# A change to a kernel

A Trainium2 kernel in raw Bass. Each change is traced through the code before it is run; then its result is given, and at the end why.

## The inputs

From the reference program:

~~~python
D_MODEL = 1024
BATCH = 1
SEQ = 1024
DEPTH = 1
MEM_LEN = 256
MIX_WIDTH = D_MODEL
GDN_HEADS = 4
GDN_HEAD_DIM = 128
GDN_WIDTH = GDN_HEADS * GDN_HEAD_DIM
CFM_WIDTH = MIX_WIDTH - GDN_WIDTH
GDN_SHORT_CONV = 4
CHUNK = 64
CFM_KERNEL = 31
XATTN_HEADS = 4
XATTN_HEAD_DIM = D_MODEL // XATTN_HEADS
D_FF = 2816
FFN_CONV = 3
EPS = 1e-6
IN_COLS = 4 * GDN_WIDTH + 2 * GDN_HEADS + 2 * CFM_WIDTH
HG_HEADS = 8
HG_DK = 128
HG_DV = D_MODEL // HG_HEADS
HG_CHUNK = 64
RET_HEADS = 8
RET_DV = D_MODEL // RET_HEADS
RET_DK = RET_DV // 2
RET_CHUNK = 128
ROPE_BASE = 10000.0
HG_Q = HG_HEADS * HG_DK
HG_V = HG_HEADS * HG_DV
RET_Q = RET_HEADS * RET_DK
RET_V = RET_HEADS * RET_DV
SPLITS = [HG_Q, HG_Q, HG_V, HG_V, RET_Q, RET_Q, RET_V, RET_V, D_MODEL, D_MODEL]
D_IN = sum(SPLITS)
_drawn_inputs = setup_inputs
def setup_inputs(seed=0):
    out = dict(first_inputs(seed))
    for name, value in second_inputs(seed + 1).items():
        if name != "x":
            out[name + "_2"] = value
    return out
def setup_inputs(seed=0):
    import zlib
    import numpy as np
    out = dict(_drawn_inputs(seed))
    spreads = {}
    factors = {'cfm_ln_b': 4.79,
     'ffn_conv_b': 4.028,
     'norm_g_2': 7.528,
     'b_ada_2': 7.663,
     'hg_lb_logits_2': 8.0,
     'hg_norm_g_2': 8.0,
     'ret_norm_g_2': 8.0}
    for name, (base, spread) in spreads.items():
        noise = np.random.default_rng([zlib.crc32(name.encode()), seed]).standard_normal(out[name].shape)
        drawn = base * np.exp(spread * noise) if base else spread * noise
        out[name] = __import__('jax').numpy.asarray(drawn.astype(out[name].dtype))
    for name, factor in factors.items():
        out[name] = (out[name] * factor).astype(out[name].dtype)
    return out
~~~

## The kernel

This version passes the check below. Parts that the changes do not touch are left out, as marked.

~~~python
from contextlib import ExitStack
import numpy as np
import concourse.bass as bass
from concourse import mybir
F32 = mybir.dt.float32
F32R = mybir.dt.float32r
I32 = mybir.dt.int32
ACT = mybir.ActivationFunctionType
ALU = mybir.AluOpType
AX_X = mybir.AxisListType.X
P = 128
D = 1024
T = 1024
NT = T // P
NK = D // P
MEM = 256
NM = MEM // P
STRIP = 2048
SC = STRIP // NK
HALF = STRIP // 2
WC = 2 * SC
EPS = 1e-6
GH, GD = 4, 128
GW = GH * GD
CW = D - GW
CT = CW // P
CTAPS = 31
# ... lines 28 to 33 left out
LEVELS = 7
HH = 8
RDK = 64
N_K, N_V = D // SC, D // SC
N_CFM = 2 * CW // SC
N_GATE = GW // WC
N_QKV = 3 * GW // SC
N_AB = 1
N_OUT = D // WC
N_Q = D // SC
N_FFN = 3 * FG
N_ADA = 3 * D // SC
N_HT = 2 * D // SC
# ... lines 47 to 62 stand in the diff
        _ring, _since = RINGS[_name], len(SLOT)
    for _ in range(_n):
        RAW_AT.append(sum(HALVES))
        HALVES.append(4 if _name in WIDE else 2)
        PART_AT.append(None if _name in UNSPLIT else len(SLOT))
        for _ in range(0 if _name in UNSPLIT else HALVES[-1]):
# ... lines 69 to 76 left out
    def __init__(self, sem, names, ahead=1, base=0):
        self.sem, self.names, self.n, self.ahead = sem, names.split(), len(names.split()), ahead
# ... lines 79 to 88 left out
def after(eng, steps, name, rnd, back=0):
    eng.wait_ge(steps.sem, steps.at(name, rnd) - back * steps.n)
# ... lines 91 to 93 left out
def build(nc, d, out):
    ctx = ExitStack()
    with ctx:
        base = (nc.sbuf_base + 63) // 64 * 64
        top = {"at": base}
        def place(name, shape, dt=F32, at=None):
            at = top if at is None else at
            size = int(np.prod(shape[1:])) * 4
            t = nc.alloc_sbuf_tensor_at(name, shape, dt, offset=at["at"])
            at["at"] += (size + 63) // 64 * 64
            return t
        def sem(name):
            return ctx.enter_context(nc.semaphore(name))
        def scratch(name, shape):
            return nc.dram_tensor(name, shape, F32, kind="Internal").ap()
        ident = place("ident", [P, P])
        ones = place("ones", [P, P])
        spare_at = top["at"]
        upto = place("upto", [P, P])
        low_masks = place("low_masks", [P, LEVELS, P])
# ... lines 114 to 122 left out
        w_raw = place("w_raw", [P, STRIP])
        w_hi = [place(f"w_hi{s}", [P, HALF], F32R) for s in range(4)]
        w_lo = [place(f"w_lo{s}", [P, HALF], F32R) for s in range(4)]
        act_hi_at = top["at"]
        act_hi = place("act_hi", [P, NK, T], F32R)
        act_lo = place("act_lo", [P, NK, T], F32R)
        ab_at = top["at"]
        ab = place("ab", [P, NT, 2 * GH])
        ada_c = place("ada_c", [P, NK])
        kT_at = top["at"]
        kT = place("kT", [P, NK, MEM])
        v_rows = place("v_rows", [P, MEM // P, D])
# ... lines 135 to 141 left out
        pp = [ctx.enter_context(nc.psum_tensor(f"pp{i}", [P, 1024], F32)) for i in range(4)]
        def bank(b):
            return pp[b // 2][:, (b % 2) * 512:(b % 2) * 512 + 512]
# ... lines 145 to 147 left out
        hT_s = scratch("hT_s", [3, D, T])
        z_s = scratch("z_s", [T, ZW])
        mod_s = scratch("mod_s", [1, 3 * D])
        w_loaded = [sem(f"w_loaded{h}") for h in range(2)]
# ... lines 152 to 158 stand in the diff
        def full(t):
            return t[tuple(slice(None) for _ in t.shape)]
# ... lines 161 to 163 left out
        def mixed(x, l, pair=None):
            sz, whole = 1 << l, x[:, :, :]
            first, pairs = (0, 2) if pair is None else (pair, 1)
# ... lines 167 to 169 left out
        def halves_ready(j, n):
            return RAW_AT[j] + n + 2
        def weights_ready(pe, j):
            pe.wait_ge(w_ready, halves_ready(j, HALVES[j]))
# ... lines 174 to 187 left out
        def product_T(pe, j, mt, dst, n=T, frees=True, acts=None, cols=P):
            hn = min(n, 512)
            high, low = acts or (act_hi, act_lo)
# ... lines 191 to 203 left out
        def product_rows(pe, j, t, dst, n=WC, first=False, final=False, acts=None, ks=range(NK)):
            high, low = acts or (act_hi, act_lo)
            per = NK // HALVES[j]
            for k in ks:
                if first and k % per == 0:
                    pe.wait_ge(w_ready, halves_ready(j, k // per + 1))
                for a, w in ((high, w_hi), (high, w_lo), (low, w_hi)):
                    last = pe.matmul(dst, a[:, k, t * P:(t + 1) * P], columns(w, j, k, 0, n),
                                     start=(k == 0 and a is high and w is w_hi), stop=(k == NK - 1 and a is low))
                    if first and k == 0 and a is high and w is w_hi:
                        begin(last)
                if final and k % per == per - 1 and k < NK - 1:
                    release(last)
            return last
# ... lines 218 to 280 left out
            def load(self, act, t):
                s = t % self.slots
                act.dma_start(self.x[s][:, :], self.src[t * P:(t + 1) * P, :]).then_inc(norm_loaded[s], 16)
# ... lines 284 to 289 left out
            def first(self, act, t):
                F = self.F
                F.done(act.activation(self.sq[:, :], self.y[:, t, :], ACT.Square, accum_out=self.small[:, t, 0:1]), "ssy")
                after(act, F, "ssy", t)
                F.done(act.activation(self.small[:, t, 1:2], self.small[:, t, 0:1], ACT.Sqrt, bias=EPS, scale=1.0 / D), "rty")
# ... lines 295 to 311 left out
            def turn(self, pe, t):
                after(pe, self.N, self.unit(), t)
                prior(pe, self.L, "lo1", t - 2)
                for k in range(NK):
                    last = pe.transpose(bank(self.pairs(t)[k // 4])[:, (k % 4) * P:(k % 4 + 1) * P], self.xn[t % 2][:, k * P:(k + 1) * P], ident[:, :])
                self.T.done(last, "turned")
# ... lines 318 to 335 left out
                N.done(dve.scalar_tensor_tensor(xn, self.y[:, t, :], self.small[:, t, 5:6], self.gx[:, :], ALU.mult, ALU.mult), "xn")
# ... lines 337 to 339 left out
            def low(self, dve, t):
                for i in range(2):
                    after(dve, self.H, f"hi{i}", t)
                    self.L.done(dve.tensor_tensor(self.part(act_lo, t, i), self.turned(t, i), self.part(act_hi, t, i).bitcast(F32), ALU.subtract), f"lo{i}")
# ... lines 344 to 350 left out
        def product_half(pe, j, mt, dst, h, frees=False):
            for k in range(NK):
                for w, a in ((w_hi, act_hi), (w_hi, act_lo), (w_lo, act_hi)):
                    last = pe.matmul(dst, columns(w, j, k, mt * P, P), a[:, k, h * 512:(h + 1) * 512],
                                     start=(k == 0 and w is w_hi and a is act_hi), stop=(k == NK - 1 and w is w_lo))
                    if frees:
                        begin(last)
                        frees = False
            return last
        class ProductNorm(Stage):
            barrier = False
            HT = NT // 2
# ... lines 363 to 390 left out
            def act(self, act):
                R, HT = self.norm, self.HT
                R.load_gains(act)
                def keep(k):
                    half, s, i = k // (N_OUT * HT), k // HT % N_OUT, k % HT
                    after(act, self.made, "made", k)
                    self.kept.done(act.activation(self.y[:, half * HT + i, s * WC:(s + 1) * WC], bank(2 * (k % 4)), ACT.Copy), "kept")
# ... lines 398 to 448 left out
        class Queries(Stage):
# ... lines 450 to 466 left out
            def act(self, act):
                R = self.prev.norm
                def keep(j):
                    h, m = j // NK, j % NK
                    after(act, self.pes, "q", j)
                    if h == 0:
                        after(act, R.N, "xn", m)
                        R.stored(act, m)
                    self.acts.done(act.activation(self.qT[:, m, h * 512:(h + 1) * 512], bank(2 * (j % 4)), ACT.Copy), "kept")
# ... lines 476 to 481 left out
        def taps(dve, V, name, rnd, dst, src, w, n, bias=None):
            for j in range(n):
# ... lines 484 to 489 left out
                else:
                    after(dve, V, f"{name}{j - 1}", rnd)
# ... lines 492 to 601 stand in the diff
                    after(dve, A, f"rt{u}", 0)
                    V.done(dve.reciprocal(self.small[:, u, 2:3], self.small[:, u, 1:2]), f"r{u}")
# ... lines 604 to 621 stand in the diff
            def __init__(self):
                super().__init__("mixin")
# ... lines 624 to 637 left out
                self.made = sem("mixin_made")
                self.params, self.ada = sem("mixin_params"), sem("mixin_ada")
                self.an = Steps(sem("mixin_act"), names(["sig0", "src0", "sig1", "sig2", "src1", "sig3", "abt", "abr", "ab0", "ab1"] + [f"silu{r}" for r in range(5)] + ["src2"]
                                                        + [f"silu{r}" for r in range(5, 12)] + ["src3"] + [f"gate{h}" for h in range(self.GATES)]), 0)
                self.glus = Steps(sem("mixin_glu"), names(f"glu{c}" for c in range(CT)), 0)
                self.longs = Steps(sem("mixin_long"), names(f"tap{c}.{j}" for c in range(CT) for j in range(CTAPS)), 0)
                self.shorts = Steps(sem("mixin_short"), names(f"tap{r}.{j}" for r in range(12) for j in range(GTAPS)), 0)
                self.stored = [sem(f"mixin_stored{s}") for s in range(2)]
                self.gate_stored = [sem(f"mixin_gate_stored{s}") for s in range(2)]
            GATES = NT
            GATE_BANKS = (0, 1, 0, 1, 5, 0, 1, 5)
            AB = 2 * CT
            def dst(self, job):
                return pp[job % 3]
# ... lines 652 to 681 left out
            def act(self, act):
# ... lines 683 to 701 left out
                act.wait_ge(self.ada, 16)
                act.activation(ada_c[:, :], self.cc[:, :], ACT.Silu)
                act.wait_ge(self.made, self.AB + 1)
# ... lines 705 to 707 left out
                act.wait_ge(self.made, self.AB + 3)
                turned = self.dst(self.AB)[:, 0:NT * 4 * GH].rearrange("p (t back ab h) -> p t back ab h", t=NT, back=2, ab=2)
                for back in range(2):
                    half = slice(2 * back, 2 * back + 2)
                    A.done(act.activation(ab[:, :, :].rearrange("p t (ab h) -> p t ab h", ab=2)[:, :, :, half], turned[:, :, back, :, half], ACT.Copy), f"ab{back}")
                for r in range(12):
# ... lines 714 to 725 left out
                    if r == 8:
                        self.delta.first_exps(act)
                    if r == 11:
# ... lines 729 to 739 stand in the diff
                        if job >= 3:
                            after(pe, self.glus, f"glu{(job - 3) // 2}", 0)
                        weights_ready(pe, strip + k)
# ... lines 743 to 749 left out
                for r in range(12):
                    j, job = FIRST_STRIP["qkv"] + r // 2, self.rows_of(r)
# ... lines 752 to 812 left out
        def recip_sqrt_refine(dve, A, V, name, rnd, m, y, tmp, extra=1.0):
# ... lines 814 to 821 left out
        class DeltaRule(Stage):
            barrier = False
            def __init__(self, src):
# ... lines 825 to 828 left out
                self.ps = Steps(sem("gdn_p_pe"), "rows ss gb kk kq ct", 0)
# ... lines 830 to 835 left out
                self.oa = Steps(sem("gdn_o_act"), "nwT vn osq on_ln on_y hi", 0)
                self.ov = Steps(sem("gdn_o_dve"), "gg oss om " + recip_sqrt_steps("on") + " oy on og s0 s1 s2 s3 lo", 0)
                self.fs = Steps(sem("gdn_cfm_pe"), "sum sumsq", 0)
# ... lines 839 to 844 stand in the diff
                b = self.buf
                self.ln = src.ln
                self.at["at"] = src.kept + 64
# ... lines 848 to 861 left out
                high, low, late = {"at": act_hi_at + 4 * T * 4}, {"at": act_hi_at + (NK + 4) * T * 4}, {"at": late_at}
# ... lines 863 to 885 left out
                self.loaded, self.gate_loaded = [sem(f"gdn_qkv_loaded{s}") for s in range(2)], [sem(f"gdn_gate_loaded{s}") for s in range(2)]
# ... lines 887 to 893 left out
            def made(self, pe):
                after(pe, self.ov, "lo", NT - 1)
                pe.wait_ge(self.last_dve, 2)
            A_, B_, K_, V_, G_, O1, O2, F_ = range(8)
# ... lines 898 to 907 left out
            def mixed(self, x, l):
# ... lines 909 to 915 stand in the diff
            def by_pair(self, x):
                return x.rearrange("p t (a h) -> p t a h", a=2)
            def sums(self):
# ... lines 919 to 924 stand in the diff
                act.dma_start(self.gn[:, :], d["gdn_norm_g"].broadcast_to((P, GD))).then_inc(self.params, 16)
                act.dma_start(self.bc[:, :], d["ada_cols"]).then_inc(self.params, 16)
            def first_exps(self, act):
# ... lines 928 to 935 left out
                act.activation(sm[:, 2], ab[:, :, GH:2 * GH], ACT.Exp, scale=-1.0).then_inc(self.prep_act, 1)
# ... lines 937 to 962 left out
            def act(self, act):
                P_, I_, O_, F = self.pa, self.ia, self.oa, self.fa
                def load(t):
                    act.dma_start(self.qkv[t % 2][:, :, :], qkvT_s.rearrange("(m p) n -> p m n", p=P)[:, :, t * P:(t + 1) * P]).then_inc(self.loaded[t % 2], 16)
# ... lines 967 to 990 left out
                for r in range(-1, NT + 2):
# ... lines 992 to 1052 left out
                    if state:
                        after(act, self.os, "o", o)
                        O_.done(act.activation(self.osq[:, :, :], self.four(self.O2), ACT.Square), "osq")
                        if o == NT - 1:
# ... lines 1057 to 1062 stand in the diff
                        after(act, O_, "on_ln", o)
# ... lines 1064 to 1080 left out
                    if o == NT - 1:
                        act.wait_ge(self.ada_turned, 1)
                        act.activation(self.mr[:, :], bank(self.F_)[0:3 * NK, 0:P], ACT.Copy).then_inc(self.ada_turned, 1)
# ... lines 1084 to 1094 left out
            def pe(self, pe):
# ... lines 1096 to 1099 left out
                def sums():
# ... lines 1101 to 1103 left out
                    for a, part in enumerate((upto, self.down)):
# ... lines 1105 to 1115 stand in the diff
                        pe.wait_ge(w_loaded[half], (RAW_AT[strip] // 2 + 1) * 16)
                    for m in range(2):
                        for k in range(NK):
                            c = k * SC + m * P
                            last = pe.matmul(bank(self.K_)[:, m:m + 1], w_raw[:, c:c + P], ada_c[:, k:k + 1], start=(k == 0), stop=(k == NK - 1))
                            if m == 1 and k == NK // 2 - 1:
                                last.then_inc(w_ready, 1)
                    last.then_inc(w_ready, 1)
# ... lines 1124 to 1146 left out
                for r in range(-1, NT + 2):
                    p, i, o = r + 1, r, r - 1
                    prep, inv, state = p < NT, 0 <= i < NT, 0 <= o < NT
# ... lines 1150 to 1155 stand in the diff
                    if r == 0:
                        after(pe, self.src.an, f"gate{self.src.GATES - 1}", 0)
                    if prep:
                        pe.wait_ge(self.loaded[p % 2], 16 * (p // 2 + 1))
# ... lines 1160 to 1179 left out
                    if o == NT - 1:
                        pe.wait_ge(self.ada_kept, N_ADA + 1)
                        pe.transpose(bank(self.F_)[0:3 * NK, 0:P], self.mc[:, :], ident[:, :]).then_inc(self.ada_turned, 1)
                    if state:
                        after(pe, self.iv, "u6", o)
                        prior(pe, self.ov, "on", o - 1)
                        for h, dst in enumerate(self.heads(self.O2)):
                            last = pe.matmul(dst, self.kbeg[o % 2][:, h, :], self.U[o % 2][:, self.of(h), :], start=True, stop=True)
# ... lines 1188 to 1193 stand in the diff
                            last = pe.matmul(dst, self.gtb[:, h, :], (upto if h < 2 else self.down)[:, :], start=True, stop=True)
# ... lines 1195 to 1198 left out
                    if state:
                        after(pe, self.oa, "nwT", o)
                        prior(pe, self.ov, "lo", o - 1)
                        for h, dst in enumerate(self.heads(self.O1)):
                            pe.matmul(dst, self.U[o % 2][:, self.of(h), :], self.vb[o % 2][:, h, :], start=True, stop=False)
                            last = pe.matmul(dst, self.nwT[:, h, :], self.S[:, h, :], start=False, stop=True)
# ... lines 1205 to 1210 stand in the diff
                            last = pe.matmul(dst, q[:, GH + h, :], q[:, GH + h, :], start=True, stop=True)
                        PP.done(last, "kk")
# ... lines 1213 to 1218 stand in the diff
                            last = pe.matmul(dst, q[:, GH + h, :], q[:, h, :], start=True, stop=True)
                        PP.done(last, "kq")
# ... lines 1221 to 1226 stand in the diff
                            pe.matmul(dst, self.qeT[o % 2][:, h, :], self.S[:, h, :], start=True, stop=False)
                            last = pe.matmul(dst, self.at_[o % 2][:, h, :], self.vn[:, h, :], start=False, stop=True)
# ... lines 1229 to 1237 left out
                    if state and o < NT - 1:
                        for h, dst in enumerate(self.heads(self.O1)):
                            last = pe.matmul(dst, self.kdec[o % 3][:, h, :], self.vn[:, h, :], start=True, stop=True)
# ... lines 1241 to 1248 stand in the diff
                        y(i, 5)
                    if inv:
# ... lines 1251 to 1256 stand in the diff
                        self.fs.done(last, "sum")
# ... lines 1258 to 1275 left out
            def dve(self, dve):
# ... lines 1277 to 1281 left out
                def sums():
# ... lines 1283 to 1287 left out
                    step(dve, dve.tensor_scalar(self.neg[:, 0, :], upto[:, :], -1.0, 1e30, ALU.add, ALU.mult), wait=False)
# ... lines 1289 to 1307 left out
                        compact(i, l + 1)
# ... lines 1309 to 1315 stand in the diff
                        dve.wait_ge(self.ada_kept, N_ADA)
# ... lines 1317 to 1447 left out
                        F.done(dve.tensor_scalar(self.cr[0][:, :], bank(self.F_)[:, 256:512], 1.0 / CW, EPS, ALU.mult, ALU.add), "v_m")
# ... lines 1449 to 1699 left out
                def first(t):
                    after(act, self.sums, "sum", (FG - 2) * NT + t)
                    N_.first(act, t)
# ... lines 1703 to 1813 left out
            def load(self, act):
                act.dma_start(self.lb[:, 0:2, :], d["lb_cols"]).then_inc(self.loaded, 16)
# ... lines 1816 to 1818 left out
            def first(self, dve):
                lb = self.lb
                dve.wait_ge(self.loaded, 16)
                dve.tensor_tensor(lb[:, 4, :], lb[:, 0, :], lb[:, 1, :], ALU.max).then_inc(self.prep, 1)
                dve.wait_ge(self.prep, 1)
                dve.tensor_tensor(lb[:, 2:4, :], lb[:, 0:2, :], lb[:, 4:5, :].broadcast_to((P, 2, NK)), ALU.subtract).then_inc(self.prep, 1)
# ... lines 1825 to 1954 left out
            def dst(self, u):
                return bank(7 - u % 2)
# ... lines 1957 to 2019 left out
            def load(self, eng, t):
                s = t % 2
                for j in (2, 1, 0):
                    eng.dma_start(self.qkb[s][:, j, :, :], hT_s[j].rearrange("(h p) n -> p h n", p=P)[:, :, t * P:(t + 1) * P]).then_inc(self.loaded[s], 16)
# ... lines 2024 to 2225 left out
            def load(self, act, t):
                s, rows = t % 2, slice(t * P, (t + 1) * P)
                if t == 0:
                    self.units.landed(act, 6)
                act.dma_start(self.qk[s][:, :, :].rearrange("p h e -> p (h e)"), z_s[rows, Z_RQ:Z_RQ + D]).then_inc(self.loaded[s], 16)
                act.dma_start(self.v[s][:, :, :].rearrange("p h e -> p (h e)"), z_s[rows, Z_RV:Z_RV + D]).then_inc(self.loaded[s], 16)
# ... lines 2232 to 2383 left out
        class Closing(Stage):
            HT = NT // 2
# ... lines 2386 to 2417 left out
                def load(t):
                    s, r = t % 2, slice(t * P, (t + 1) * P)
                    act.dma_start(self.rz[s][:, :], z_s[r, Z_RZ:Z_RZ + D]).then_inc(self.loaded[s], 16)
                    if t < self.HT:
                        act.dma_start(self.gb[s][:, :], z_s[r, Z_GB:Z_GB + D]).then_inc(self.loaded[s], 16)
                    act.dma_start(self.on[s][:, :], ob_s[r, :]).then_inc(self.loaded[s], 16)
                    act.dma_start(self.m[s][:, :], ma_s[r, :]).then_inc(self.loaded[s], 16)
# ... lines 2425 to 2480 left out
                def turn(t):
                    after(pe, V, "m", t)
                    if t >= 2:
                        after(pe, V, "lo", t - 2)
                    for j in range(NK):
                        last = pe.transpose(pp[t % 2][:, j * P:(j + 1) * P], self.m[t % 2][:, j * P:(j + 1) * P], ident[:, :])
                    PE.done(last, "turn")
# ... lines 2488 to 2509 left out
            def dve(self, dve):
# ... lines 2511 to 2529 left out
                def low(t):
                    after(dve, A, "hi", t)
                    V.done(tt(act_lo[:, :, t * P:(t + 1) * P], pp[t % 2][:, :].rearrange("p (h e) -> p h e", h=NK),
                              act_hi[:, :, t * P:(t + 1) * P].bitcast(F32), ALU.subtract), "lo")
                def add(k, half, strip, t):
# ... lines 2535 to 2540 left out
                    if k % (N_OUT * self.HT) == 0:
                        dve.wait_ge(self.x_loaded[half], 16)
# ... lines 2543 to 2548 left out
                    self.ndve.done(dve.scalar_tensor_tensor(self.y[:, t, :], self.y[:, t, :], self.small[:, t, 2:3], self.gx[:, :], ALU.mult, ALU.mult), "xn")
# ... lines 2550 to 2567 left out
        ma_s, ob_s = scratch("ma_s", [T, D]), scratch("ob_s", [T, D])
# ... lines 2569 to 2577 stand in the diff
        Attention(xq)
        xo = ProductNorm("xo", FIRST_STRIP["o"], x_s, rows[4], rows[3])
        ffn = Ffn(START2, xo)
# ... lines 2581 to 2583 left out
        hg.barrier = False
# ... lines 2585 to 2588 left out
        def _(sp):
            for r in range(NHALVES):
# ... lines 2591 to 2594 left out
                sp.wait_ge(w_ready, r + 1)
                sp.dma_start(w_raw[:, h * HALF:(h + 1) * HALF], d["weights"][r]).then_inc(w_loaded[h], 16)
        @block.gpsimd
        def _(pool):
# ... lines 2599 to 2604 stand in the diff
                elif j == FIRST_STRIP["z"]:
                    after(pool, ffn.norm.L, "lo1", NT - 1)
                    ffn.norm.settled(pool)
                for i in range(HALVES[j]):
                    r, q = RAW_AT[j] + i, PART_AT[j] + i
                    h, s = r % 2, SLOT[q]
                    raw, hi, lo = w_raw[:, h * HALF:(h + 1) * HALF], w_hi[s][:, :], w_lo[s][:, :]
                    pool.wait_ge(w_loaded[h], (r // 2 + 1) * 16)
                    if USED_BEFORE[q]:
                        pool.wait_ge(w_used, USED_BEFORE[q])
                    pool.tensor_copy(hi, raw).then_inc(w_split, 1)
                    pool.wait_ge(w_split, q + 1)
                    pool.tensor_tensor(lo, raw, hi.bitcast(F32), ALU.subtract).then_inc(w_ready, 1)
        @block.tensor
        def _(pe):
            done = 0
            for st in stages:
                st.pe_first(pe)
                st.pe(pe)
                if st.barrier:
# ... lines 2625 to 2629 left out
        def _(act):
# ... lines 2631 to 2641 left out
        def _(dve):
# ... lines 2643 to 2650 left out
def shape_constants():
    f = np.float32
    i = np.arange(P)
    low = np.zeros((P, LEVELS, P), f)
# ... lines 2655 to 2669 left out
    for j in range(HH // 2):
        for half in range(2):
            rows = slice(half * RDK, (half + 1) * RDK)
# ... lines 2673 to 2681 left out
def weight_stream(w):
    def strips(m, c0, n, width=SC):
        for j in range(n):
            s = m[:, c0 + j * width:c0 + (j + 1) * width].reshape(NK, P, -1).transpose(1, 0, 2)
            o = np.zeros((P, NK, SC), np.float32)
            o[:, :, :s.shape[2]] = s
            yield from o.reshape(P, 2, HALF).transpose(1, 0, 2)
    def wide(m, c0, n):
        for j in range(n):
            s = m[:, c0 + j * WC:c0 + (j + 1) * WC].reshape(NK, P, WC).transpose(1, 0, 2)
            yield from s.reshape(P, 4, HALF).transpose(1, 0, 2)
# ... lines 2693 to 2702 stand in the diff
# ... lines 2703 to 2710 left out
    hq, hf, hi, hz, rq, rk, rv, rz, ga, gb = np.cumsum([0, D, D, D, D, 512, 512, D, D, D])
# ... lines 2712 to 2715 left out
    for half in range(2):
# ... lines 2717 to 2748 left out
~~~

## The check

Each version is built for the chip and then run in the instruction-level simulator with its race detector on. The run must end, and the outputs must be finite and agree with the reference within bounds. A version can fail by a data race, a semaphore race, a deadlock, NaN or inf, wrong values, a read of memory that it has not written, or a refusal by the build. The simulator fills memory that was never written with NaN and refuses most reads of bytes that still belong to an earlier tile.

## Change 1, to the kernel above

~~~diff
--- before.py
+++ after.py
@@ -47,16 +47,22 @@
 N_HI = D // WC
 N_Z = (512 + 512 + 5 * D) // WC
 N_GB = D // WC
-ORDER = [("k", N_K), ("v", N_V), ("cfm", N_CFM), ("ab", N_AB), ("qkv", N_QKV), ("gate", N_GATE), ("ada", N_ADA),
+ADA_JOBS = (0, 2, 2, 2, 2, 1, 1, 1, 1, 0, 0)
+MEM_STRIPS = [("k", j) for j in range(N_K)] + [("v", j) for j in range(N_V)]
+DURING_DELTA, _a = [], 0
+for _r, _n in enumerate(ADA_JOBS[1:]):
+    DURING_DELTA += [(f"mem{_r}", 1)] * (_r < len(MEM_STRIPS)) + [(f"ada{_j}", 1) for _j in range(_a, _a + _n)]
+    _a += _n
+ORDER = [("cfm", N_CFM), ("ab", N_AB), ("qkv", N_QKV), ("gate", N_GATE), *DURING_DELTA,
          ("out", 2 * N_OUT), ("q", 2 * N_Q), ("o", 2 * N_OUT), ("ffn", N_FFN), ("hf_hq", 2 * N_HT),
          ("z", N_HI + N_Z), ("gb_late", N_GB), ("out2", 2 * N_OUT)]
 WIDE = ("gate", "out", "o", "z", "gb_late", "out2")
-UNSPLIT = ("ada",)
+UNSPLIT = [name for name, _ in DURING_DELTA]
 FIRST_STRIP = {}
-RINGS = {"k": (0, 1, 2, 3), "out": (0, 1, 2, 3, 4, 5), "ffn": (0, 1, 2, 3), "z": (4, 5, 2, 3, 0, 1)}
+RINGS = {"cfm": (0, 1, 2, 3), "out": (0, 1, 2, 3, 4, 5), "ffn": (0, 1, 2, 3), "z": (4, 5, 2, 3, 0, 1)}
 HALVES, RAW_AT, PART_AT = [], [], []
 SLOT, USED_BEFORE = [], []
-_ring, _since, _held = RINGS["k"], 0, {}
+_ring, _since, _held = RINGS["cfm"], 0, {}
 for _name, _n in ORDER:
     FIRST_STRIP[_name] = len(HALVES)
     if _name in RINGS:
@@ -152,7 +158,7 @@
         w_split, w_ready, w_used = sem("w_split"), sem("w_ready"), sem("w_used")
         consts_loaded = sem("consts_loaded")
         pe_stage, act_stage, dve_stage = sem("pe_stage"), sem("act_stage"), sem("dve_stage")
-        CONSTS = [(ident, "c_ident"), (ones, "c_ones"), (upto, "c_upto"), (low_masks, "c_low")]
+        CONSTS = [(ones, "c_ones"), (upto, "c_upto"), (low_masks, "c_low")]
         LATE = [(up_masks, "c_up"), (ret_decay, "c_decay"), (ret_xi, "c_xi"), (ret_zeta, "c_zeta"), (ret_gc, "c_gc"),
                 (cos_t, "c_cos"), (sin_t, "c_sin")]
         late_loaded, mod_loaded = sem("late_loaded"), sem("mod_loaded")
@@ -492,110 +498,103 @@
                     ins = dve.scalar_tensor_tensor(dst[:, j:T], src[:, 0:T - j], w(k), dst[:, j:T], ALU.mult, ALU.add)
                 V.done(ins, f"{name}{j}")
         class Front(Stage):
+            barrier = False
             SLOTS = 4
             def __init__(self):
                 super().__init__("front")
                 b = self.buf
-                self.mh, self.ml = b("mh", [P, NK, MEM], F32R), b("ml", [P, NK, MEM], F32R)
-                self.rows = [b(f"mem{s}", [P, D]) for s in range(NM)] + [b(f"x{s}", [P, D]) for s in range(self.SLOTS)]
+                self.rows = [b(f"x{s}", [P, D]) for s in range(self.SLOTS)] + [b(f"mem{s}", [P, D]) for s in range(NM)]
                 self.xn = [b(f"xn{s}", [P, D]) for s in range(2)]
                 self.sq = b("sq", [P, D])
                 self.gx, self.gm = b("gx", [P, D]), b("gm", [P, D])
                 self.small = b("small", [P, NM + NT, 4])
+                self.turned_mem = place("front_turned_mem", [P, NK, MEM], F32, {"at": kT_at + 4 * NK * MEM})
                 self.loaded = [sem(f"front_loaded{s}") for s in range(NM + self.SLOTS)]
-                self.gains = [sem("front_gain_mem"), sem("front_gain_x")]
+                self.gains, self.unit_loaded = [sem("front_gain_x"), sem("front_gain_mem")], sem("front_unit_loaded")
                 names = " ".join
-                self.n = NM + NT
+                self.n = NT + NM
                 self.pn = Steps(sem("front_turned"), names(f"turned{u}" for u in range(self.n)), 0)
-                self.made, self.kept = sem("front_made"), sem("front_kept")
                 an = []
                 for u in range(self.n + 1):
                     an += [f"ss{u}", f"rt{u}"] * (u < self.n) + [f"hi{u - 1}"] * (u > 0)
                 self.an = Steps(sem("front_act"), names(an), 0)
                 vn = []
                 for u in range(self.n + 1):
-                    vn += [f"r{u}", f"xn{u}"] * (u < self.n) + [f"lo{u - 1}"] * (u > 0)
+                    vn += [f"r{u}", f"xn{u}"] * (u < self.n) + [f"lo{u - 1}"] * (0 < u <= NT)
                 self.vn = Steps(sem("front_dve"), names(vn), 0)
             def slot(self, u):
-                return u if u < NM else NM + (u - NM) % self.SLOTS
+                return u % self.SLOTS if u < NT else self.SLOTS + u - NT
             def row(self, u):
                 return self.rows[self.slot(u)][:, :]
             def target(self, high, u):
-                if u < NM:
-                    return (self.mh if high else self.ml)[:, :, u * P:(u + 1) * P]
-                return (act_hi if high else act_lo)[:, :, (u - NM) * P:(u - NM + 1) * P]
+                if u >= NT:
+                    return self.turned_mem[:, :, (u - NT) * P:(u - NT + 1) * P]
+                return (act_hi if high else act_lo)[:, :, u * P:(u + 1) * P]
             def turned(self, u):
-                return pp[u % 2][:, :].rearrange("p (k n) -> p k n", k=NK)
-            def dst(self, strip, m):
-                return bank(4 + (2 * strip + m) % 4)[:, 0:MEM]
+                return pp[2 + u % 2][:, :].rearrange("p (k n) -> p k n", k=NK)
             def act(self, act):
                 A, V, PE = self.an, self.vn, self.pn
                 def load(u):
-                    src = d["mem"][u * P:(u + 1) * P, :] if u < NM else d["x"][(u - NM) * P:(u - NM + 1) * P, :]
+                    src = d["x"][u * P:(u + 1) * P, :] if u < NT else d["mem"][(u - NT) * P:(u - NT + 1) * P, :]
                     act.dma_start(self.row(u), src).then_inc(self.loaded[self.slot(u)], 16)
                 load(0)
-                load(1)
-                act.dma_start(self.gm[:, :], rows[6]).then_inc(self.gains[0], 16)
+                act.dma_start(self.gx[:, :], rows[0]).then_inc(self.gains[0], 16)
+                act.dma_start(full(ident), d["c_ident"]).then_inc(self.unit_loaded, 16)
+                for u in range(1, self.SLOTS):
+                    load(u)
                 for t, name in CONSTS:
                     act.dma_start(full(t), d[name]).then_inc(consts_loaded, 16)
-                load(NM)
-                act.dma_start(self.gx[:, :], rows[0]).then_inc(self.gains[1], 16)
-                for u in range(NM + 1, NM + self.SLOTS):
-                    load(u)
+                act.dma_start(self.gm[:, :], rows[6]).then_inc(self.gains[1], 16)
+                load(NT)
+                load(NT + 1)
                 def squares(u):
-                    act.wait_ge(self.loaded[self.slot(u)], 16 * (1 if u < NM else (u - NM) // self.SLOTS + 1))
+                    act.wait_ge(self.loaded[self.slot(u)], 16 * (u // self.SLOTS + 1 if u < NT else 1))
                     A.done(act.activation(self.sq[:, :], self.row(u), ACT.Square, accum_out=self.small[:, u, 0:1]), f"ss{u}")
                     after(act, A, f"ss{u}", 0)
                     A.done(act.activation(self.small[:, u, 1:2], self.small[:, u, 0:1], ACT.Sqrt, bias=EPS, scale=1.0 / D), f"rt{u}")
                 def high(u):
                     after(act, PE, f"turned{u}", 0)
                     A.done(act.activation(self.target(True, u), self.turned(u), ACT.Copy), f"hi{u}")
-                    if u >= NM and u + self.SLOTS < self.n:
+                    if u + self.SLOTS < NT:
                         load(u + self.SLOTS)
-                def keep(strip):
-                    for m in range(2):
-                        act.wait_ge(self.made, strip * 2 + m + 1)
-                        if strip < N_K:
-                            o = kT[:, 2 * strip + m, :]
-                        else:
-                            o = v_rows[:, m, (strip - N_K) * SC:(strip - N_K + 1) * SC]
-                        act.activation(o, self.dst(strip, m), ACT.Copy).then_inc(self.kept, 1)
                 for u in range(self.n):
                     squares(u)
                     if u >= 1:
                         high(u - 1)
-                    if u >= 4:
-                        keep(u - 4)
                 high(self.n - 1)
-                keep(self.n - 4)
-                keep(self.n - 3)
             def pe(self, pe):
                 A, V, PE = self.an, self.vn, self.pn
                 def turn(u):
                     after(pe, V, f"xn{u}", 0)
-                    if u >= 2:
+                    if u >= NT + 2:
+                        after(pe, A, f"hi{u - 2}", 0)
+                    elif u >= 2:
                         after(pe, V, f"lo{u - 2}", 0)
                     for k in range(NK):
-                        last = pe.transpose(pp[u % 2][:, k * P:(k + 1) * P], self.xn[u % 2][:, k * P:(k + 1) * P], ident[:, :])
+                        last = pe.transpose(pp[2 + u % 2][:, k * P:(k + 1) * P], self.xn[u % 2][:, k * P:(k + 1) * P], ident[:, :])
                     PE.done(last, f"turned{u}")
-                def product(strip):
-                    j = FIRST_STRIP["k"] + strip
-                    weights_ready(pe, j)
-                    for m in range(2):
-                        if strip >= 2:
-                            pe.wait_ge(self.kept, 2 * (strip - 2) + m + 1)
-                        if strip < N_K:
-                            last = product_T(pe, j, m, self.dst(strip, m), n=MEM, frees=(m == 0), acts=(self.mh, self.ml))
-                        else:
-                            last = product_rows(pe, j, m, self.dst(strip, m), n=SC, first=(m == 0), acts=(self.mh, self.ml))
-                        last.then_inc(self.made, 1)
+                def first(k, h):
+                    j = FIRST_STRIP["cfm"] + k
+                    if h == 0:
+                        weights_ready(pe, j)
+                    return product_half(pe, j, 0, self.mixin.dst(k)[:, h * 512:(h + 1) * 512], h, frees=(k == 0 and h == 0))
+                pe.wait_ge(self.unit_loaded, 16)
+                for u in range(NT // 2):
+                    turn(u)
+                after(pe, V, f"lo{NT // 2 - 1}", 0)
+                first(0, 0)
+                turn(4)
+                turn(5)
+                first(1, 0)
+                turn(6)
+                turn(7)
+                after(pe, V, f"lo{NT - 1}", 0)
+                first(0, 1).then_inc(self.mixin.made, 1)
+                turn(NT)
+                turn(NT + 1)
+                first(1, 1).then_inc(self.mixin.made, 1)
                 pe.wait_ge(consts_loaded, 16 * len(CONSTS))
-                turn(0)
-                turn(1)
-                after(pe, V, "lo1", 0)
-                for u in range(NM, self.n):
-                    turn(u)
-                    product(u - NM)
+                after(pe, A, f"hi{self.n - 1}", 0)
             def dve(self, dve):
                 A, V, PE = self.an, self.vn, self.pn
                 def scale(u):
@@ -604,18 +603,17 @@
                     after(dve, V, f"r{u}", 0)
                     if u >= 2:
                         after(dve, PE, f"turned{u - 2}", 0)
-                    if u == 0 or u == NM:
-                        dve.wait_ge(self.gains[u // NM], 16)
-                    gain = self.gm if u < NM else self.gx
+                    if u == 0 or u == NT:
+                        dve.wait_ge(self.gains[u // NT], 16)
+                    gain = self.gx if u < NT else self.gm
                     V.done(dve.scalar_tensor_tensor(self.xn[u % 2][:, :], self.row(u), self.small[:, u, 2:3], gain[:, :], ALU.mult, ALU.mult), f"xn{u}")
                 def low(u):
                     after(dve, A, f"hi{u}", 0)
                     V.done(dve.tensor_tensor(self.target(False, u), self.turned(u), self.target(True, u).bitcast(F32), ALU.subtract), f"lo{u}")
                 for u in range(self.n):
                     scale(u)
-                    if u >= 1:
+                    if 1 <= u <= NT:
                         low(u - 1)
-                low(self.n - 1)
         BACKWARDS = (6, 7, 10, 11)
         class MixIn(Stage):
             barrier = False
@@ -729,11 +727,11 @@
                         source(3)
                 self.qkv_stored(act)
             def pe(self, pe):
-                job = 0
                 A = self.an
                 def done(last):
                     last.then_inc(self.made, 1)
-                for c in range(CT):
+                job = 2
+                for c in range(1, CT):
                     strip = FIRST_STRIP["cfm"] + 2 * (c // 2)
                     m = c % 2
                     for k in range(2):
@@ -839,6 +837,8 @@
                 self.fa = Steps(sem("gdn_cfm_act"), "sq v_ln v_y", 0)
                 self.fv = Steps(sem("gdn_cfm_dve"), "cent v_m v_a v_b v_c v_r n0 n1 n2 n3 a0 a1 a2 a3", 0)
                 self.ada_kept = sem("gdn_ada_kept")
+                self.moved = [place(f"gdn_mem{n}", [P, GH, T], F32, {"at": act_hi_at + 4 * n * NK * T}) for n in range(2)]
+                self.mem_moved, self.mem_kept = sem("gdn_mem_moved"), sem("gdn_mem_kept")
                 self.ada_stored, self.ada_turned = sem("gdn_ada_stored"), sem("gdn_ada_turned")
                 self.last_act, self.last_dve = sem("gdn_last_act"), sem("gdn_last_dve")
                 self.at["at"] = src.kept
@@ -909,7 +909,7 @@
                 return mixed(x, l).rearrange("p (h b) two n -> p h b two n", h=2)
             def heads(self, b):
                 return [bank(b)[:, h * P:(h + 1) * P] for h in range(GH)]
-            ADA = (0, 2, 2, 2, 2, 1, 1, 1, 1, 0, 0)
+            ADA = ADA_JOBS
             def ada_of(self, r):
                 first = sum(self.ADA[:r + 1])
                 return range(first, first + self.ADA[r + 1])
@@ -919,6 +919,39 @@
                 return bank(self.O1)[:, 0:32].rearrange("p (a t h) -> p t a h", a=2, t=NT)
             def totals(self):
                 return bank(self.O1)[:, 32:64].rearrange("p (t h) -> p t h", t=NT)
+            def mem_part(self, k, m=None):
+                x = self.moved[k // GH][:, k % GH, T - MEM:T]
+                return x if m is None else x[:, m * P:(m + 1) * P]
+            def mem_sums(self, m):
+                return bank(self.F_)[:, m * MEM:(m + 1) * MEM]
+            def move_mem(self, pool):
+                mem = self.front.turned_mem
+                pool.wait_ge(self.src.made, self.src.AB + 2 + 12 + self.src.GATES)
+                for n, part in enumerate(self.moved):
+                    pool.tensor_copy(part[:, :, T - MEM:T], mem[:, GH * n:GH * n + GH, :]).then_inc(self.mem_moved, 1)
+            def mem_product(self, pe, r, part):
+                m, half = part // 2, part % 2
+                strip, (kind, _) = FIRST_STRIP[f"mem{r}"], MEM_STRIPS[r]
+                if part == 0:
+                    if r == 0:
+                        pe.wait_ge(self.mem_moved, 2)
+                        after(pe, self.src.longs, f"tap{CT - 1}.{CTAPS - 1}", 0)
+                        weights_ready(pe, strip - 1)
+                    pe.wait_ge(self.mem_kept, 2 * r)
+                if m == 0:
+                    pe.wait_ge(w_loaded[half], (RAW_AT[strip] // 2 + 1) * 16)
+                for k in range(half * NK // 2, (half + 1) * NK // 2):
+                    w = w_raw[:, k * SC:(k + 1) * SC]
+                    lhs, rhs = (w[:, m * P:(m + 1) * P], self.mem_part(k)) if kind == "k" else (self.mem_part(k, m), w)
+                    last = pe.matmul(self.mem_sums(m), lhs, rhs, start=(k == 0), stop=(k == NK - 1))
+                if m:
+                    last.then_inc(w_ready, 1)
+            def keep_mem(self, act, r):
+                strip, (kind, j) = FIRST_STRIP[f"mem{r}"], MEM_STRIPS[r]
+                act.wait_ge(w_ready, halves_ready(strip, 2))
+                for m in range(2):
+                    o = kT[:, 2 * j + m, :] if kind == "k" else v_rows[:, m, j * SC:(j + 1) * SC]
+                    act.activation(o, self.mem_sums(m), ACT.Copy).then_inc(self.mem_kept, 1)
             def load_params(self, act):
                 act.dma_start(self.al[:, 0, :], d["gdn_dt_bias"].broadcast_to((P, GH))).then_inc(self.params, 16)
                 act.dma_start(self.al[:, 1, :], d["gdn_a_log"].broadcast_to((P, GH))).then_inc(self.params, 16)
@@ -1057,6 +1090,8 @@
                             act.preload_act_table_set("natural_log_exp_and_others")
                     if inv:
                         self.copy_y(act, i, 5)
+                    if 0 <= r < len(MEM_STRIPS):
+                        self.keep_mem(act, r)
                     if state:
                         after(act, self.ov, "on_m", o)
                         O_.done(act.activation(self.s4[:, 6, :], self.s4[:, 5, :], ACT.Ln), "on_ln")
@@ -1105,11 +1140,9 @@
                         pe.matmul(bank(self.O1)[:, a * 16:a * 16 + 16].rearrange("p (t h) -> p t h", t=NT), part[:, :], g[:, :, a, :], start=True, stop=True)
                     pe.matmul(bank(self.O1)[:, 32:64], ones[:, :], self.g[:, :, :].rearrange("p t h -> p (t h)"), start=True, stop=True).then_inc(self.prep_pe, 1)
                 def ada(j):
-                    strip = FIRST_STRIP["ada"] + j
+                    strip = FIRST_STRIP[f"ada{j}"]
                     if j:
                         pe.wait_ge(self.ada_kept, j)
-                    else:
-                        weights_ready(pe, strip - 1)
                     if prep:
                         after(pe, self.pv, "l3", p)
                     for half in range(2):
@@ -1150,6 +1183,9 @@
                     f, fq = r % 2, r // 2
                     jobs = list(self.ada_of(r))
                     q = self.qkv[p % 2]
+                    def mem(part):
+                        if 0 <= r < len(MEM_STRIPS):
+                            self.mem_product(pe, r, part)
                     gates(0, 1, 2, 3, 4, 5)
                     if p == 0:
                         sums()
@@ -1188,6 +1224,7 @@
                         O.done(last, "wT")
                     if inv:
                         dd(i, 1)
+                    mem(0)
                     if prep:
                         after(pe, self.pv, "n_m", p)
                         for h, dst in enumerate(self.heads(self.G_)):
@@ -1205,6 +1242,7 @@
                         O.done(last, "vnew")
                     if inv:
                         dd(i, 2)
+                    mem(1)
                     if prep:
                         after(pe, self.pv, "kdec", p)
                         for h, dst in enumerate(self.heads(self.K_)):
@@ -1213,6 +1251,9 @@
                         gates(8)
                     if inv:
                         y(i, 3)
+                    if 0 <= r - 1 < NT:
+                        after(pe, self.fv, "v_m" if f == 0 else "cent", (r - 1) // 2)
+                    mem(2)
                     if prep:
                         after(pe, self.pv, "vb", p)
                         for h, dst in enumerate(self.heads(self.V_)):
@@ -1221,6 +1262,7 @@
                         gates(9, 10)
                     if inv:
                         dd(i, 3)
+                    mem(3)
                     if state:
                         after(pe, self.oa, "vn", o)
                         for h, dst in enumerate(self.heads(self.O2)):
@@ -1241,8 +1283,6 @@
                         O.done(last, "ds")
                     if inv:
                         dd(i, 4)
-                    if 0 <= r - 1 < NT:
-                        after(pe, self.fv, "v_m" if f == 0 else "cent", (r - 1) // 2)
                     for j in jobs[:1]:
                         ada(j)
                     if inv:
@@ -1251,6 +1291,8 @@
                         dd(i, 5)
                     if r == 0:
                         after(pe, self.src.longs, f"tap{CT - 1}.{CTAPS - 1}", 0)
+                    if 0 <= r < len(MEM_STRIPS):
+                        pe.wait_ge(self.mem_kept, 2 * r + 2)
                     if f == 0 and 0 <= fq < 4:
                         for c in range(CT):
                             last = pe.matmul(bank(self.F_)[:, 256:512], ones[:, :], self.conv_part(c, fq), start=(c == 0), stop=(c == CT - 1))
@@ -1309,7 +1351,7 @@
                 def compact(i, l):
                     (IV if l > 1 else PV).done(dve.tensor_copy(natural(self.Tc[i % 2][:, :, :], l), mixed(self.Tm[i % 2], l)), f"x{l}")
                 def ada(j):
-                    dve.wait_ge(w_ready, halves_ready(FIRST_STRIP["ada"] + j, 2))
+                    dve.wait_ge(w_ready, halves_ready(FIRST_STRIP[f"ada{j}"], 2))
                     part = slice(2 * j, 2 * j + 2)
                     tt(self.mc[:, part], bank(self.K_)[:, 0:2], self.bc[:, part], ALU.add).then_inc(self.ada_kept, 1)
                     if j == N_ADA - 1:
@@ -2569,9 +2611,10 @@
         m_s = scratch("m_s", [T, D])
         rows = [d["norm_rows"][j].broadcast_to((P, D)) for j in range(9)]
         START1, START2 = arena, kT_at
-        Front()
+        front = Front()
         mixin = MixIn()
         delta = DeltaRule(mixin)
+        front.mixin, delta.front = mixin, front
         mix = ProductNorm("mix", FIRST_STRIP["out"], d["x"], rows[2], rows[1])
         delta.fill, mix.source = mix, delta
         xq = Queries(mix)
@@ -2599,6 +2642,7 @@
             pool.sem_inc(w_ready, 2)
             for j in SPLIT_STRIPS:
                 if j == FIRST_STRIP["out"]:
+                    delta.move_mem(pool)
                     pool.wait_ge(w_ready, halves_ready(j, 0))
                 elif j == FIRST_STRIP["out"] + 1:
                     pool.wait_ge(delta.last_dve, 2)
@@ -2693,10 +2737,14 @@
     w_in, w_in2 = w["w_in"][0], w["w_in_2"][0]
     qkv, gate, abl = w_in[:, 0:3 * GW], w_in[:, 3 * GW:4 * GW], w_in[:, 4 * GW:4 * GW + 2 * GH]
     a, b = w_in[:, 4 * GW + 2 * GH:4 * GW + 2 * GH + CW], w_in[:, 4 * GW + 2 * GH + CW:]
-    out = [*strips(w["xa_w_kv"][0], 0, N_K + N_V)]
+    out = []
     for j in range(N_CFM // 2):
         out += [*strips(a, j * SC, 1), *strips(b, j * SC, 1)]
-    out += [*strips(abl, 0, 1, width=2 * GH), *strips(qkv, 0, N_QKV), *wide(gate, 0, N_GATE), *strips(w["w_ada_2"][0], 0, N_ADA)]
+    out += [*strips(abl, 0, 1, width=2 * GH), *strips(qkv, 0, N_QKV), *wide(gate, 0, N_GATE)]
+    mem, ada = list(strips(w["xa_w_kv"][0], 0, N_K + N_V)), list(strips(w["w_ada_2"][0], 0, N_ADA))
+    for name, _ in DURING_DELTA:
+        j = int(name[3:])
+        out += (mem if name[:3] == "mem" else ada)[2 * j:2 * j + 2]
     for m in ("w_out", "xa_w_q", "xa_w_o"):
         for half in range(2):
             out += [*strips(w[m][0], 0, N_Q)] if m == "xa_w_q" else [*wide(w[m][0], 0, N_OUT)]
~~~

### Trace

1. Hunks in order.
- Stream tables: `ADA_JOBS`, `MEM_STRIPS` and `DURING_DELTA` replace "k", "v" and "ada". `UNSPLIT` gains mem strips, and the ring starts at "cfm".
- `CONSTS` loses ident.
- Front: barrier off, x units before mem units, mem turned into `turned_mem` over `v_rows`, and PSUM pp[2]/pp[3] for turns. The first two cfm jobs go into pp[0]/pp[1] and increment `mixin.made`.
- MixIn `pe` starts at job 2, c=1.
- DeltaRule: `moved`, `mem_moved`, `mem_kept`, `mem_product`, `keep_mem`, bank F_ (7). The `fv` wait moves earlier and `weights_ready` moves out of `ada`.
- Wiring `front.mixin` and `delta.front`, Pool `move_mem`, and the host `weight_stream`.

2. Stream order. SC = 256, so N_K = N_V = 4 and N_ADA = 12. `ADA_JOBS[1:]` sums to 4·2+4·1 = 12. The order is mem0 ada0 ada1, mem1 ada2 ada3, and so on to mem7 ada11. PE in round r runs mem(0..3), then `ada_of(r)`; for r=0 that is range(0,2). The host takes `int(name[3:])` and two halves per strip, in the same order. Matches.

3. `w_raw` release. SP loads half r after `w_ready >= r+1`, and consuming half r-2 gives (r-2)+1+2 = r+1. In `mem_product`, part 0 reads half 0 for m=0 and part 1 reads half 1. Part 2 reads half 0 for m=1 and increments; part 3 does the same for half 1. Each increment follows the last read, and the Trainium skill's TensorE page says matmuls complete in program order. The first PE increment after Pool's comes behind `weights_ready(pe, strip - 1)` at r=0, so moving that wait out of `ada(0)` loses nothing.

4. Front units. n = 10. DVE order is r,xn then lo: u=8 gives r8 xn8 lo7, and u=9 gives r9 xn9 only. `vn` lists lo{u-1} for 0<u<=8, which agrees. ACT's `an` has ss9 rt9 hi8 and then hi9, matching the loop plus `high(9)`. Slots: x uses u%4, waiting for count 1 for u=0..3 and 2 for u=4..7; mem uses slots 4 and 5 with count 1. Reload of slot u%4 follows `high(u)`, thus turned u, thus xn u.

5. Could Front deadlock? PE turns 0..3 and waits lo3. DVE reaches lo3 after scale(4), which needs turned2 and rt4; load(4) follows high(0). turn(5) needs xn5, so turned3. turn(7) needs xn7, so turned5. lo7 needs scale(8), so turned6, the gm gain and squares(8), and hi7, so turned7, and nothing later on PE. turn(9) needs xn9, so turned7. No cycle.

6. PSUM in Front. Turns alternate pp[2] and pp[3]. turn(8) waits lo6 and turn(9) waits lo7, the last readers of those tensors. `first(k,h)` writes pp[0] and pp[1], a separate bank for each h. h=0 reads tokens 0..511, behind lo3; h=1 is behind lo7. MixIn job 2 writes pp[2] after `after(pe, A, f"hi{self.n - 1}", 0)`, and hi8 is earlier on ACT. Job 3 reuses pp[0] behind glu0.

7. Does dropping the barrier expose aliased stage buffers? ACT leaves Front only after turned9, which implies xn9, lo7 and every transpose. Its later loads and writes are therefore ordered. DVE may leave after issuing xn9 while PE still reads xn. A first MixIn DVE write that waits for an ACT sigmoid is ordered; the opening lines of MixIn `dve` are left out. `taps` clips its ranges (`dst[:, j:T]`, `src[:, 0:T - j]`), so printed lines show no pad clearing.

8. `begin` count: only `k == 0 and h == 0` begins. Strips 0 and 1 are both read again by c=1, so a begin at strip 1 would release strip 0 too early. The MixIn `frees` lines are left out, and so is the accounting; nothing printed contradicts it.

9. Constants. ident has `unit_loaded`, waited on before turn(0). The other three are waited for by PE before MixIn, with 16*3 = 48. Users on DVE come behind later PE results.

10. `turned_mem` placement. kT takes 8·256·4 = 8192 bytes, and the new tensor starts at kT_at+8192, exactly `v_rows` (2·1024·4 = 8192). `v_rows` is first written at r=4, while both Pool copies are waited for at r=0 through `mem_moved` 2. hi8 and hi9 reach Pool through PE's wait and then `made`. No stale read.

11. `moved` placement. Part 0 is the first 16 KiB of act_hi and part 1 the first 16 KiB of act_lo; DeltaRule's `high` and `low` start 16 KiB in. Pool waits for made = 8+2+12+8 = 30. Suspicion: ACT waits for `AB + 3` on the a/b transpose, so is the total 31? `rows_of(r)` suggests one qkv product between the a/b product and its transpose, which would give 8+1+1+1+11+8 = 30. The PE lines are left out, so this is consistent but unproved.

12. Are columns 768..1023 overwritten by the delta outputs too soon? If output o lands at column 128·o of the first four k, o=6 writes 768..895, which mem7 reads in round 7. Its hi follows osq, which waits for "o"; PE issues "o" after `mem(3)`, and matmuls finish in order. o=7 comes in round 8, when no mem strip remains. Ordered.

13. Bank 7. mem_sums(0) takes columns 0..255 and mem_sums(1) 256..511, run one after the other. The second `start` clears bits of a finished group, which harms no data. PE waits for `mem_kept` 2r+2 before CFM sums and 2r before the next m=0. ACT's keep waits for both increments.

14. DVE reads columns 256..511 of bank 7 in cent and v_m, and the wait for it comes only before `mem(2)`. Could `mem(0)` collide by bank? The sum is made at the end of PE round r-1. `mem(0)` follows `dd(i, 1)`, which depends on DVE work of round r-1. If cent sits before that work in DVE round r-1, the strict FIFO orders it. Its position is left out. The same unseen position decides whether the earlier wait could stall; a place there in round r-1 is safe for that as well.

15. ACT and PE cycle: `keep_mem` follows `copy_y(i, 5)`, and y(i,5) does not need `mem_kept` 2r+2. PE's wait comes after it. The `longs` wait at r=0 now precedes `kk`; MixIn's vector work comes before DeltaRule's in stage order, so no cycle appears.

16. Operands. F32 matmuls use `w_raw` and `moved`, N=256. k strips give kT[:, 2j+m] = wᵀ·mem; v strips give token rows m. Pool copies touch SBUF only. Front's buffers shrink by 16 KiB.

17. Weighing. No printed line gives a certain fault. The riskiest new access is PE writing bank 7 in `mem(0)` near DVE's cent/v_m read, closed as far as can be seen by the DVE dependence in `dd(i, 1)`. Next is the read of `moved` in round 7, closed by "o" being issued after `mem(3)`. The forecast is a pass, with the remaining risk in the bank 7 order and the 30 count.

Verdict before the run: it passes the check (chance of passing: 71 in 100).

### Result

The version passed the check. It also gave the right result on a Trainium2 chip.

## Why change 1 passed

A near version failed with a data race:

~~~text
PsumBankConflict: PSUM bank conflict (core 0): PE WRITE(pp3) and the earlier DVE READ(pp3) both use PSUM bank 7, partitions 0-31, and nothing orders them: the earlier instruction is DVE instruction #244 and engine PE is only synchronized with DVE instructions through #229.
[cut]
~~~

From that version to this one:

~~~diff
--- before.py
+++ after.py
@@ -936,4 +936,5 @@
                     if r == 0:
                         pe.wait_ge(self.mem_moved, 2)
+                        after(pe, self.src.longs, f"tap{CT - 1}.{CTAPS - 1}", 0)
                         weights_ready(pe, strip - 1)
                     pe.wait_ge(self.mem_kept, 2 * r)
~~~

The weakest place is the first memory product, which brings the first delta-stage write of bank 7 forward. It goes to `bank(self.F_)` (`F_` is 7) in `mem(0)` of round 0. In the passing kernel, `after(pe, self.src.longs, f"tap{CT - 1}.{CTAPS - 1}", 0)` stood just ahead of the column sums into that bank, later in round 0. `mem(0)` now comes before that wait.

The change therefore repeats the wait inside `mem_product`, under `part == 0` and `r == 0`. The long taps count on the one semaphore of `longs`, in the order of its names, so the wait for the last name covers them all.

The near version lacks only this line. Its message names a PE write of pp3, bank 7, against DVE read #244, with PE synchronized only through #229. The pair is likely the first memory matmul and a long-convolution tap. The tap operands are left out, but this one wait removes the conflict.

The deciding rule is a skill page's: PE and VectorE must be ordered per PSUM bank and quadrant, and the message applies it. Inside the delta stage, `mem_kept` orders ACT's copies before the next write of the bank.

The trace in hindsight. The outcome was right, but the reason given for bank 7 was not the one that holds it. Steps 14 and 17 name the right write, `mem(0)`, but set it against cent/v_m and close it with `dd(i, 1)`. In round 0 the hazard is a DVE read that only the `longs` wait orders.

Step 15 is false: "MixIn's vector work comes before DeltaRule's in stage order". PE passes `after(pe, self.pv, "n_m", p)` in round -1, so that DVE instruction is at most #229. Read #244, which the wait on the last tap covers, is later. Long taps therefore run after delta work has begun.

The pass settles the `made` count of 30 (step 11) and the absence of a deadlock. Steps 7, 8, 9, 11, 12 and 14 leaned on left-out lines.

To carry over. When new matmuls write a PSUM bank earlier than its former first use in a stage, check that every wait guarding that former use, especially one for an earlier stage's reader, now stands before the new write.
